# First full version of a fused GLA + forgetting-attention block with DeepNorm, convolution-gated MLP and per-layer embedding gate, using split fp32r matmuls and one shared pool of 8 KiB SBUF slots

A Trainium2 kernel in Tile, reviewed for correctness before it was run.

## The reference

~~~python
import jax, jax.numpy as jnp
from jax import lax
import numpy as np
D_MODEL = 2048
BATCH = 1
SEQ = 256
DEPTH = 1
GLA_HEADS = 4
GLA_DK = D_MODEL // (2 * GLA_HEADS)
GLA_DV = D_MODEL // GLA_HEADS
GLA_RANK = 16
GLA_TAU = 16.0
GLA_CHUNK = 64
FOX_HEADS = 8
FOX_DH = 128
FOX_BLOCK = 128
D_FF = 5632
CONV_W = 3
PLE_DIM = 256
LN_EPS = 1e-5
RMS_EPS = 1e-6
ALPHA = (2 * DEPTH) ** 0.25
BETA = (8 * DEPTH) ** -0.25
GLA_QK = GLA_HEADS * GLA_DK
GLA_V = GLA_HEADS * GLA_DV
FOX_W = FOX_HEADS * FOX_DH
SPLITS = (GLA_QK, GLA_QK, GLA_V, GLA_V, GLA_RANK,
          FOX_W, FOX_W, FOX_W, FOX_HEADS,
          D_MODEL, D_MODEL)
N_IN = sum(SPLITS)
kernel_name = "hybrid_gla_fox_gated_merge_deepnorm"
def layer_norm(x, g, b):
    xf = x.astype(jnp.float32)
    mu = jnp.mean(xf, -1, keepdims=True)
    var = jnp.mean(jnp.square(xf - mu), -1, keepdims=True)
    return ((xf - mu) * lax.rsqrt(var + LN_EPS) * g.astype(jnp.float32)
            + b.astype(jnp.float32)).astype(x.dtype)
def gla_chunked(q, k, v, log_a):
    B, S, H, DK = q.shape
    DV = v.shape[-1]
    n = S // GLA_CHUNK
    def to_chunks(t):
        return t.reshape(B, n, GLA_CHUNK, H, t.shape[-1]).transpose(1, 0, 3, 2, 4)
    qc, kc, vc, gc = (to_chunks(t) for t in (q, k, v, log_a))
    causal = jnp.tril(jnp.ones((GLA_CHUNK, GLA_CHUNK), bool))[:, :, None]
    def step(state, inp):
        qb, kb, vb, gb = inp
        bcum = jnp.cumsum(gb, axis=-2)
        inter = jnp.einsum('bhck,bhkv->bhcv', qb * jnp.exp(bcum), state)
        diff = bcum[..., :, None, :] - bcum[..., None, :, :]
        decay = jnp.exp(jnp.where(causal, diff, -jnp.inf))
        attn = jnp.einsum('bhtk,bhsk,bhtsk->bhts', qb, kb, decay)
        intra = jnp.einsum('bhts,bhsv->bhtv', attn, vb)
        blast = bcum[..., -1:, :]
        state = (jnp.exp(blast[..., 0, :])[..., None] * state
                 + jnp.einsum('bhsk,bhsv->bhkv', kb * jnp.exp(blast - bcum), vb))
        return state, inter + intra
    s0 = jnp.zeros((B, H, DK, DV), jnp.float32)
    _, o = lax.scan(step, s0, (qc, kc, vc, gc))
    return o.transpose(1, 0, 3, 2, 4).reshape(B, S, H, DV)
def fox_attention(q, k, v, log_f):
    B, S, H, Dh = q.shape
    nb = S // FOX_BLOCK
    c = jnp.cumsum(log_f, axis=1).transpose(0, 2, 1)
    qh = q.transpose(0, 2, 1, 3) * (Dh ** -0.5)
    kh = k.transpose(0, 2, 1, 3)
    vh = v.transpose(0, 2, 1, 3)
    qb = qh.reshape(B, H, nb, FOX_BLOCK, Dh).transpose(2, 0, 1, 3, 4)
    cb = c.reshape(B, H, nb, FOX_BLOCK).transpose(2, 0, 1, 3)
    pos_k = jnp.arange(S)
    def block(args):
        i, q_i, c_i = args
        pos_q = i * FOX_BLOCK + jnp.arange(FOX_BLOCK)
        s = (jnp.einsum('bhqd,bhkd->bhqk', q_i, kh)
             + c_i[..., :, None] - c[..., None, :])
        s = jnp.where(pos_k[None, :] <= pos_q[:, None], s, -jnp.inf)
        pr = jax.nn.softmax(s, axis=-1)
        return jnp.einsum('bhqk,bhkd->bhqd', pr, vh)
    o = lax.map(block, (jnp.arange(nb), qb, cb))
    return o.transpose(1, 0, 3, 2, 4).reshape(B, S, H, Dh)
def token_mixers(x, w_in, w_gla_lr, b_gla_lr, gla_norm_g, b_forget,
                 w_branch_gla, w_branch_fox, w_out):
    B, S, _ = x.shape
    f32 = jnp.float32
    proj = x @ w_in
    offsets = np.cumsum(SPLITS)[:-1].tolist()
    gq, gk, gv, gr, glr, fq, fk, fv, ff, ma, mb = jnp.split(proj, offsets, axis=-1)
    q = gq.reshape(B, S, GLA_HEADS, GLA_DK).astype(f32) * (GLA_DK ** -0.5)
    k = gk.reshape(B, S, GLA_HEADS, GLA_DK).astype(f32)
    v = gv.reshape(B, S, GLA_HEADS, GLA_DV).astype(f32)
    log_a = (jax.nn.log_sigmoid((glr @ w_gla_lr + b_gla_lr).astype(f32))
             / GLA_TAU).reshape(B, S, GLA_HEADS, GLA_DK)
    o = gla_chunked(q, k, v, log_a)
    o = o * lax.rsqrt(jnp.mean(o * o, -1, keepdims=True) + RMS_EPS) * gla_norm_g.astype(f32)
    o = (o.reshape(B, S, GLA_V) * jax.nn.silu(gr.astype(f32))).astype(x.dtype)
    y_gla = o @ w_branch_gla
    fqh = fq.reshape(B, S, FOX_HEADS, FOX_DH).astype(f32)
    fkh = fk.reshape(B, S, FOX_HEADS, FOX_DH).astype(f32)
    fvh = fv.reshape(B, S, FOX_HEADS, FOX_DH).astype(f32)
    log_f = jax.nn.log_sigmoid((ff + b_forget).astype(f32))
    of = fox_attention(fqh, fkh, fvh, log_f).reshape(B, S, FOX_W).astype(x.dtype)
    y_fox = of @ w_branch_fox
    merged = jax.nn.sigmoid(ma) * y_gla + jax.nn.sigmoid(mb) * y_fox
    return merged @ w_out
def causal_dwconv(h, w, b):
    S = h.shape[1]
    hp = jnp.pad(h, ((0, 0), (CONV_W - 1, 0), (0, 0)))
    y = b
    for j in range(CONV_W):
        y = y + hp[:, j:j + S, :] * w[j]
    return y
def conv_gated_mlp(x, w_gate, w_up, conv_w, conv_b, w_down):
    g = causal_dwconv(x @ w_gate, conv_w, conv_b)
    h = jax.nn.gelu(g) * (x @ w_up)
    return h @ w_down
def setup_inputs(seed: int = 0) -> dict:
    key = jax.random.key(seed)
    ks = jax.random.split(key, 24)
    f32 = jnp.float32
    def nrm(k, shape, scale):
        return jax.random.normal(k, shape, f32) * scale
    L = DEPTH
    return {
        "x": nrm(ks[0], (BATCH, SEQ, D_MODEL), 1.0),
        "p": nrm(ks[1], (DEPTH, BATCH, SEQ, PLE_DIM), 1.0),
        "w_in": nrm(ks[2], (L, D_MODEL, N_IN), D_MODEL ** -0.5),
        "w_gla_lr": nrm(ks[3], (L, GLA_RANK, GLA_QK), GLA_RANK ** -0.5),
        "b_gla_lr": nrm(ks[4], (L, GLA_QK), 0.1),
        "gla_norm_g": 1.0 + nrm(ks[5], (L, GLA_DV), 0.02),
        "b_forget": jax.random.uniform(ks[6], (L, FOX_HEADS), f32, 1.0, 5.0),
        "w_branch_gla": nrm(ks[7], (L, GLA_V, D_MODEL), GLA_V ** -0.5),
        "w_branch_fox": nrm(ks[8], (L, FOX_W, D_MODEL), FOX_W ** -0.5),
        "w_out": nrm(ks[9], (L, D_MODEL, D_MODEL), BETA * D_MODEL ** -0.5),
        "ln1_g": 1.0 + nrm(ks[10], (L, D_MODEL), 0.02),
        "ln1_b": nrm(ks[11], (L, D_MODEL), 0.02),
        "w_gate": nrm(ks[12], (L, D_MODEL, D_FF), D_MODEL ** -0.5),
        "w_up": nrm(ks[13], (L, D_MODEL, D_FF), D_MODEL ** -0.5),
        "conv_w": nrm(ks[14], (L, CONV_W, D_FF), CONV_W ** -0.5),
        "conv_b": nrm(ks[15], (L, D_FF), 0.02),
        "w_down": nrm(ks[16], (L, D_FF, D_MODEL), BETA * D_FF ** -0.5),
        "ln2_g": 1.0 + nrm(ks[17], (L, D_MODEL), 0.02),
        "ln2_b": nrm(ks[18], (L, D_MODEL), 0.02),
        "w_ple_gate": nrm(ks[19], (L, D_MODEL, D_MODEL), D_MODEL ** -0.5),
        "w_ple_proj": nrm(ks[20], (L, PLE_DIM, D_MODEL), BETA * PLE_DIM ** -0.5),
    }
def reference(x, p, w_in, w_gla_lr, b_gla_lr, gla_norm_g, b_forget,
              w_branch_gla, w_branch_fox, w_out, ln1_g, ln1_b,
              w_gate, w_up, conv_w, conv_b, w_down, ln2_g, ln2_b,
              w_ple_gate, w_ple_proj):
    for i in range(DEPTH):
        mix = token_mixers(x, w_in[i], w_gla_lr[i], b_gla_lr[i], gla_norm_g[i],
                           b_forget[i], w_branch_gla[i], w_branch_fox[i], w_out[i])
        x = layer_norm(ALPHA * x + mix, ln1_g[i], ln1_b[i])
        ffn = conv_gated_mlp(x, w_gate[i], w_up[i], conv_w[i], conv_b[i], w_down[i])
        x = layer_norm(ALPHA * x + ffn, ln2_g[i], ln2_b[i])
        x = x + jax.nn.sigmoid(x @ w_ple_gate[i]) * (p[i] @ w_ple_proj[i])
    return x
_drawn_inputs = setup_inputs
def setup_inputs(seed=0):
    import zlib
    import numpy as np
    out = dict(_drawn_inputs(seed))
    spreads = {}
    factors = {'w_gla_lr': 3.426,
     'b_gla_lr': 8.0,
     'gla_norm_g': 8.0,
     'ln1_g': 2.847,
     'ln1_b': 2.868,
     'conv_b': 8.0,
     'ln2_g': 2.95,
     'ln2_b': 2.962}
    for name, (base, spread) in spreads.items():
        noise = np.random.default_rng([zlib.crc32(name.encode()), seed]).standard_normal(out[name].shape)
        drawn = base * np.exp(spread * noise) if base else spread * noise
        out[name] = __import__('jax').numpy.asarray(drawn.astype(out[name].dtype))
    for name, factor in factors.items():
        out[name] = (out[name] * factor).astype(out[name].dtype)
    return out
~~~

## The kernel

A first version; none has passed the check yet.

The kernel runs the whole layer for 256 tokens in one launch, streaming every large weight as 1 MiB units. It splits weights and activations into fp32r high and low parts, so three fast products stand in for an fp32 matmul. Gated linear attention is computed as a masked 256-token score matrix, built from a binary hierarchy of decay levels whose exponents never go positive. The attention mixers are generators pulled between weight units, so their small work fills gaps in the projection stream.

~~~python
from contextlib import ExitStack
import numpy as np
import concourse.bass as bass
import concourse.tile as tile
from concourse import mybir
from concourse._compat import with_exitstack
F32 = mybir.dt.float32
F32R = mybir.dt.float32r
U8 = mybir.dt.uint8
AF = mybir.ActivationFunctionType
ALU = mybir.AluOpType
AX = mybir.AxisListType
PSUM = bass.MemoryType.PSUM
DRAM = bass.MemoryType.DRAM
P = 128
D = 2048
S = 256
DFF = 5632
NF = DFF // P
H = 4
DK = 256
FH = 8
TAU = 16.0
ALPHA = 2 ** 0.25
LN_EPS = 1e-5
RMS_EPS = 1e-6
NEG = -1.0e30
MS = 72
FROW = 32
OROW = 64
OFF = dict(gq=0, gk=1024, gv=2048, gr=4096, glr=6144, fq=6160, fk=7184, fv=8208,
           ff=9232, ma=9240, mb=11288)
@with_exitstack
def tile_block(ctx: ExitStack, tc: tile.TileContext, wu, wsm, xT_in, x_in, pT_in, wlr,
               chan, gnorm, lng, ident_in, mask_in, cmask_in, sel_in, out):
    nc = tc.nc
    cst = ctx.enter_context(tc.tile_pool(name="cst", bufs=1))
    ring = ctx.enter_context(tc.tile_pool(name="ring", bufs=4))
    big = ctx.enter_context(tc.tile_pool(name="big", bufs=15))
    sm = ctx.enter_context(tc.tile_pool(name="sm", bufs=2))
    early = ctx.enter_context(ExitStack())
    ec = early.enter_context(tc.tile_pool(name="ec", bufs=1))
    pmm = ctx.enter_context(tc.tile_pool(name="pmm", bufs=6, space=PSUM))
    pmx = ctx.enter_context(tc.tile_pool(name="pmx", bufs=2, space=PSUM))
    dr = ctx.enter_context(tc.tile_pool(name="dr", bufs=1, space=DRAM))
    def s8(shape, dt=F32, name=None):
        return big.tile(shape, dt, tag="S8", name=name)
    def t1(name):
        return sm.tile([P, 256], F32, tag="t1", bufs=6, name=name)
    def t2(name):
        return sm.tile([P, 512], F32, tag="t2", bufs=6, name=name)
    def mmtile(name):
        return pmm.tile([P, 512], F32, tag="mm", name=name)
    def mxtile(name):
        return pmx.tile([P, 512], F32, tag="mx", name=name)
    def copy(o, i, scale=1.0):
        nc.scalar.activation(o, i, AF.Copy, bias=0.0, scale=scale)
    ctx.enter_context(tc.manual_schedule(engines={mybir.EngineType.SP}))
    nc.scalar.preload_act_table_set("natural_log_exp_and_others")
    n_prep = [0]
    ready = {}
    def prep():
        u = n_prep[0]
        n_prep[0] += 1
        raw = ring.tile([P, 2048], F32, tag="raw", bufs=3, name=f"raw{u}")
        nc.sync.dma_start(raw, wu[u])
        his, los = [], []
        for h in range(2):
            src = raw[:, h * 1024:(h + 1) * 1024]
            hi = ring.tile([P, 1024], F32R, tag="hi", name=f"hi{u}_{h}")
            copy(hi, src)
            lo = ring.tile([P, 1024], F32R, tag="lo", name=f"lo{u}_{h}")
            nc.vector.tensor_tensor(lo, src, hi.bitcast(F32), ALU.subtract)
            his.append(hi)
            los.append(lo)
        ready[u] = (his, los)
    n_used = [0]
    NU = wu.shape[0]
    def unit():
        u = n_used[0]
        n_used[0] += 1
        while n_prep[0] < min(NU, u + 2):
            prep()
        return ready.pop(u)
    xT = []
    for g in range(4):
        t = s8([P, 4, 512], F32R, name=f"xT{g}")
        xT.append(t)
    for g in range(4):
        raw = ring.tile([P, 4, 256], F32, tag="raw", bufs=3, name=f"xraw{g}")
        nc.sync.dma_start(raw, xT_in[:, 4 * g:4 * g + 4, :])
        copy(xT[g][:, :, 0:256], raw)
        nc.vector.tensor_tensor(xT[g][:, :, 256:512], raw,
                                xT[g][:, :, 0:256].bitcast(F32), ALU.subtract)
    chn = cst.tile([P, chan.shape[1]], F32, name="chn")
    nc.sync.dma_start(chn, chan)
    c_blr, c_bf = 0, 8
    c_g1, c_b1, c_g2, c_b2 = 9, 25, 41, 57
    c_cw = 73
    c_cb = c_cw + 3 * NF
    ident = cst.tile([P, P], F32, name="ident")
    nc.sync.dma_start(ident, ident_in)
    mask = ec.tile([P, 8, 256], U8, name="mask")
    maskf = ring.tile([P, 8, P], F32, tag="raw", bufs=3, name="maskf")
    nc.sync.dma_start(maskf, mask_in)
    for t in range(2):
        nc.gpsimd.tensor_copy(mask[:, :, t * P:t * P + P], maskf)
    cmask = ec.tile([P, 384], F32, name="cmask")
    nc.sync.dma_start(cmask, cmask_in)
    sel = ec.tile([MS, FH], F32, name="sel")
    nc.sync.dma_start(sel, sel_in)
    gnb = ec.tile([P, 512], F32, name="gnb")
    nc.sync.dma_start(gnb, gnorm.broadcast_to([P, 512]))
    reset = ec.tile([P, 512], F32, name="reset")
    nc.gpsimd.memset(reset, 1.0)
    nc.gpsimd.memset(reset.rearrange("p (a b) -> p a b", b=128)[:, :, 0:1], 0.0)
    def w_unit(ps, hi, lo, act, kts, first, last, hoff=0):
        n = len(kts)
        for i, kt in enumerate(kts):
            a = act[kt // 4]
            w0 = (hoff + i) * P
            nc.tensor.matmul(ps, lhsT=hi[i // 8 if hoff == 0 else 0][:, w0 % 1024:w0 % 1024 + P],
                             rhs=a[:, kt % 4, :], start=first and i == 0, stop=False)
            nc.tensor.matmul(ps[:, 256:512],
                             lhsT=lo[i // 8 if hoff == 0 else 0][:, w0 % 1024:w0 % 1024 + P],
                             rhs=a[:, kt % 4, 0:256], start=False, stop=last and i == n - 1)
    def comb(ps, o, scale=1.0, m=P):
        tmp = t1("tmp")
        copy(tmp[:m], ps[:m, 256:512], scale)
        if scale == 1.0:
            nc.vector.tensor_tensor(o, ps[:m, 0:256], tmp[:m], ALU.add)
        else:
            nc.vector.scalar_tensor_tensor(o, ps[:m, 0:256], scale, tmp[:m],
                                           ALU.mult, ALU.add)
    def x_mm(banks, w, act, kt, toks, first, last):
        hi, lo = w
        a = act[kt // 4]
        for t in toks:
            ah = a[:, kt % 4, t * P:t * P + P]
            al = a[:, kt % 4, 256 + t * P:256 + t * P + P]
            for c in range(2):
                nc.tensor.matmul(banks[t][c], lhsT=ah, rhs=hi[:, c * 512:c * 512 + 512],
                                 start=first, stop=False)
            for c in range(2):
                nc.tensor.matmul(banks[t][c], lhsT=ah, rhs=lo[:, c * 512:c * 512 + 512],
                                 start=False, stop=False)
            for c in range(2):
                nc.tensor.matmul(banks[t][c], lhsT=al, rhs=hi[:, c * 512:c * 512 + 512],
                                 start=False, stop=last)
    mixers = []
    def pull(n):
        for _ in range(n):
            while mixers:
                try:
                    next(mixers[0])
                    break
                except StopIteration:
                    mixers.pop(0)
    def x_half(name, act, K, evac, pulls=1, split_tail=False):
        banks = [[mmtile(f"{name}_{t}{c}") for c in range(2)] for t in range(2)]
        n = K // 2
        main = n - 2 if split_tail else n
        for i in range(main):
            hi, lo = unit()
            for j in range(2):
                kt = 2 * i + j
                x_mm(banks, (hi[j], lo[j]), act, kt, (0, 1), kt == 0, kt == K - 1)
            pull(pulls)
        if split_tail:
            us = [unit(), unit()]
            for t in range(2):
                for i in range(2):
                    hi, lo = us[i]
                    for j in range(2):
                        kt = 2 * (main + i) + j
                        x_mm(banks, (hi[j], lo[j]), act, kt, (t,), False, kt == K - 1)
                for c in range(2):
                    evac(t, c, banks[t][c])
            return
        for t in range(2):
            for c in range(2):
                evac(t, c, banks[t][c])
    smr = ring.tile([P, 16, MS], F32, tag="raw", bufs=3, name="smr")
    nc.sync.dma_start(smr, wsm)
    smh, sml = [], []
    for h in range(2):
        src = smr[:, 8 * h:8 * h + 8, :]
        hi = ring.tile([P, 8, MS], F32R, tag="hi", name=f"smh{h}")
        copy(hi, src)
        lo = ring.tile([P, 8, MS], F32R, tag="lo", name=f"sml{h}")
        nc.vector.tensor_tensor(lo, src, hi.bitcast(F32), ALU.subtract)
        smh.append(hi)
        sml.append(lo)
    ps = mmtile("ps_sm")
    for kt in range(16):
        a = xT[kt // 4]
        nc.tensor.matmul(ps[:MS], lhsT=smh[kt // 8][:, kt % 8, :], rhs=a[:, kt % 4, :],
                         start=kt == 0, stop=False)
        nc.tensor.matmul(ps[:MS, 256:512], lhsT=sml[kt // 8][:, kt % 8, :],
                         rhs=a[:, kt % 4, 0:256], start=False, stop=kt == 15)
    smT = t1("smT")[:MS]
    comb(ps, smT, m=MS)
    wlrt = s8([16, 1024], name="wlrt")
    nc.sync.dma_start(wlrt, wlr)
    def log_sigmoid(z, o, m, n):
        az = t2("az")
        nc.scalar.activation(az[:m, :n], z, AF.Abs, bias=0.0, scale=1.0)
        nc.scalar.activation(az[:m, :n], az[:m, :n], AF.Exp, bias=0.0, scale=-1.0)
        nc.scalar.activation(az[:m, :n], az[:m, :n], AF.Ln, bias=1.0, scale=1.0)
        nc.vector.scalar_tensor_tensor(o, z, 0.0, az[:m, :n], ALU.min, ALU.subtract)
    fL = ec.tile([MS, 256], F32, name="fL")
    fR = ec.tile([MS, 256], F32, name="fR")
    nc.gpsimd.memset(fL, 0.0)
    nc.gpsimd.memset(fR, 0.0)
    nc.gpsimd.memset(fL[OROW:OROW + 8], 1.0)
    nc.gpsimd.memset(fR[FROW:FROW + 8], 1.0)
    zf = t2("zf")
    nc.vector.tensor_scalar(zf[:MS, :256], smT, chn[:MS, c_bf:c_bf + 1], None, ALU.add)
    log_sigmoid(zf[:MS, :256], zf[:MS, 256:512], MS, 256)
    ones = t1("ones")
    nc.gpsimd.memset(ones, 1.0)
    nc.vector.tensor_tensor_scan(zf[:MS, :256], ones[:MS], zf[:MS, 256:512], 0.0,
                                 ALU.mult, ALU.add)
    nc.vector.tensor_copy(fL[FROW:FROW + 8], zf[FROW:FROW + 8, :256])
    nc.vector.tensor_scalar(fR[OROW:OROW + 8], zf[OROW:OROW + 8, :256], -1.0, None, ALU.mult)
    gq, gk, gb = [s8([P, H, 512], name=n) for n in ("gq", "gk", "gb")]
    def gla_gates(h):
        psg = mxtile(f"psg{h}")
        for c in range(2):
            n = (2 * h + c) * P
            nc.tensor.matmul(psg[:, c * 256:c * 256 + 256], lhsT=wlrt[:, n:n + P],
                             rhs=smT[0:16, :], start=True, stop=True)
        z = t2("z")
        for c in range(2):
            nc.scalar.activation(z[:, c * 256:c * 256 + 256], psg[:, c * 256:c * 256 + 256],
                                 AF.Identity, scale=1.0,
                                 bias=chn[:, c_blr + 2 * h + c:c_blr + 2 * h + c + 1])
        g = t2("g")
        log_sigmoid(z, g, P, 512)
        nc.vector.tensor_tensor_scan(gb[:, h, :], reset, g, 0.0,
                                     ALU.mult, ALU.add)
    def gates_gen():
        for h in range(H):
            gla_gates(h)
            yield
    mixers.append(gates_gen())
    fq = s8([P, 8, 256], name="fq")
    fk = s8([P, 8, 256], name="fk")
    fv = s8([P, 2, 1024], name="fv")
    for nm, dst, sc in (("fq", fq, P ** -0.5), ("fk", fk, 1.0)):
        for n in range(8):
            hi, lo = unit()
            ps = mmtile(f"ps{nm}{n}")
            w_unit(ps, hi, lo, xT, range(16), True, True)
            comb(ps, dst[:, n, :], sc)
            pull(1)
    def ev_fv(t, c, ps):
        copy(fv[:, t, c * 512:c * 512 + 512], ps)
    x_half("fv", xT, 16, ev_fv)
    while mixers:
        pull(1)
    nc.scalar.preload_act_table_set("exp_and_others")
    ofT = [s8([P, 4, 512], F32R, name=f"ofT{i}") for i in range(2)]
    def fox_gen():
        for h in range(FH):
            rh = t1("rh")[:MS]
            nc.vector.tensor_scalar(rh, fR, sel[:, h:h + 1], None, ALU.mult)
            pl = mxtile(f"pl{h}")
            for t, (o, n) in enumerate(((0, 128), (128, 256))):
                nc.tensor.matmul(pl[:, o:o + n], lhsT=fq[:, h, t * P:t * P + P],
                                 rhs=fk[:, h, 0:n], start=True, stop=False)
                nc.tensor.matmul(pl[:, o:o + n], lhsT=fL[:, t * P:t * P + P],
                                 rhs=rh[:, 0:n], start=False, stop=True)
            lg = t2("lg")[:, 0:384]
            nc.vector.tensor_tensor(lg, pl[:, 0:384], cmask, ALU.add)
            st = sm.tile([P, 8], F32, tag="fst", name="fst")
            nc.vector.tensor_reduce(st[:, 0:1], lg[:, 0:128], AX.X, ALU.max, negate=True)
            nc.vector.tensor_reduce(st[:, 1:2], lg[:, 128:384], AX.X, ALU.max, negate=True)
            yield
            for t, (o, n) in enumerate(((0, 128), (128, 256))):
                nc.scalar.activation(lg[:, o:o + n], lg[:, o:o + n], AF.Exp,
                                     bias=st[:, t:t + 1], scale=1.0,
                                     accum_out=st[:, 2 + t:3 + t])
            nc.vector.reciprocal(st[:, 4:6], st[:, 2:4])
            for t, (o, n) in enumerate(((0, 128), (128, 256))):
                nc.vector.tensor_scalar(lg[:, o:o + n], lg[:, o:o + n], st[:, 4 + t:5 + t],
                                        None, ALU.mult)
            pt = mxtile(f"pt{h}")
            for i in range(3):
                nc.tensor.transpose(pt[:, i * P:i * P + P], lg[:, i * P:i * P + P], ident)
            pts = t2("pts")[:, 0:384]
            copy(pts, pt[:, 0:384])
            yield
            po = mxtile(f"po{h}")
            nc.tensor.matmul(po[:, 0:256], lhsT=fv[:, 0, h * P:h * P + P], rhs=pts[:, 0:256],
                             start=True, stop=False)
            nc.tensor.matmul(po[:, 128:256], lhsT=fv[:, 1, h * P:h * P + P],
                             rhs=pts[:, 256:384], start=False, stop=True)
            dst = ofT[h // 4][:, h % 4, :]
            copy(dst[:, 0:256], po[:, 0:256])
            nc.vector.tensor_tensor(dst[:, 256:512], po[:, 0:256],
                                    dst[:, 0:256].bitcast(F32), ALU.subtract)
            yield
    mixers.append(fox_gen())
    for nm, dst, sc in (("q", gq, 1.0 / 16.0), ("k", gk, 1.0)):
        for n in range(8):
            hi, lo = unit()
            ps = mmtile(f"ps{nm}{n}")
            w_unit(ps, hi, lo, xT, range(16), True, True)
            h, c = n // 2, n % 2
            comb(ps, dst[:, h, c * 256:c * 256 + 256], sc)
            pull(2)
    while mixers:
        pull(1)
    at = {}
    kq = s8([P, 4, 512], name="kq")
    nc.gpsimd.memset(kq, 0.0)
    kd, qd = [kq[:, i, :] for i in (0, 1)], [kq[:, i, :] for i in (2, 3)]
    at_all = s8([P, H, 384], name="at")
    nc.gpsimd.memset(at_all, 0.0)
    def a_gen():
        it = 0
        for h in range(H):
            q = gq[:, h, :]
            k = gk[:, h, :]
            b = gb[:, h, :]
            A = at[h] = at_all[:, h, :]
            for lev in range(9):
                if lev == 0:
                    kk, qq = k, q
                else:
                    L = 1 << lev
                    h2 = L // 2
                    kk, qq = kd[it % 2], qd[it % 2]
                    it += 1
                    v = lambda t: t.rearrange("p (n l) -> p n l", l=L)
                    e = t2("e")
                    mid = v(b)[:, :, h2 - 1:h2]
                    if lev < 8:
                        nc.vector.tensor_tensor(v(e), v(b), mid.broadcast_to([P, 512 // L, L]),
                                                ALU.subtract)
                        up = v(e)[:, :, h2:L]
                    else:
                        nc.vector.tensor_tensor(v(e)[:, :, 0:h2], v(b)[:, :, 0:h2],
                                                mid.broadcast_to([P, 2, h2]), ALU.subtract)
                        up = v(b)[:, :, h2:L]
                    nc.scalar.activation(v(e)[:, :, h2:L], up, AF.Exp, bias=0.0,
                                         scale=1.0 / TAU)
                    nc.scalar.activation(v(e)[:, :, 0:h2], v(e)[:, :, 0:h2], AF.Exp, bias=0.0,
                                         scale=-1.0 / TAU)
                    nc.vector.tensor_tensor(v(qq)[:, :, h2:L], v(q)[:, :, h2:L],
                                            v(e)[:, :, h2:L], ALU.mult)
                    nc.vector.tensor_tensor(v(kk)[:, :, 0:h2], v(k)[:, :, 0:h2],
                                            v(e)[:, :, 0:h2], ALU.mult)
                    yield
                pa = mxtile(f"pa{h}_{lev}")
                if lev < 8:
                    for t in range(2):
                        for c in range(2):
                            o = c * 256 + t * P
                            nc.tensor.matmul(pa[:, t * P:t * P + P], lhsT=kk[:, o:o + P],
                                             rhs=qq[:, o:o + P], start=c == 0, stop=c == 1)
                    nc.vector.copy_predicated(A[:, 0:256], mask[:, lev, :], pa[:, 0:256])
                else:
                    for c in range(2):
                        o = c * 256
                        nc.tensor.matmul(pa[:, 0:P], lhsT=kk[:, o:o + P],
                                         rhs=qq[:, o + P:o + 2 * P], start=c == 0, stop=c == 1)
                    copy(A[:, 256:384], pa[:, 0:P])
                yield
    mixers.append(a_gen())
    vg = [s8([P, 2, 2, 512], name=f"vg{h}") for h in range(H)]
    for nh in range(2):
        def ev_v(t, c, ps, nh=nh):
            copy(vg[2 * nh + c][:, 0, t, :], ps)
        x_half(f"gv{nh}", xT, 16, ev_v, pulls=2)
    for nh in range(2):
        def ev_r(t, c, ps, nh=nh):
            th = t2("th")
            nc.scalar.activation(th, ps, AF.Tanh, bias=0.0, scale=0.5)
            nc.vector.scalar_tensor_tensor(th, th, 1.0, ps, ALU.add, ALU.mult)
            nc.vector.scalar_tensor_tensor(vg[2 * nh + c][:, 1, t, :], th, 0.5, gnb,
                                           ALU.mult, ALU.mult)
        x_half(f"gr{nh}", xT, 16, ev_r, pulls=2)
    oT = [None] * H
    def o_gen():
        for h in range(H):
            oT[h] = s8([P, 4, 512], F32R, name=f"oT{h}")
            for t in range(2):
                po = mxtile(f"go{h}_{t}")
                if t == 0:
                    nc.tensor.matmul(po, lhsT=at[h][:, 0:128], rhs=vg[h][:, 0, 0, :],
                                     start=True, stop=True)
                else:
                    nc.tensor.matmul(po, lhsT=at[h][:, 256:384], rhs=vg[h][:, 0, 0, :],
                                     start=True, stop=False)
                    nc.tensor.matmul(po, lhsT=at[h][:, 128:256], rhs=vg[h][:, 0, 1, :],
                                     start=False, stop=True)
                sq = t2("sq")
                st = sm.tile([P, 2], F32, tag="gst", name="gst")
                nc.scalar.activation(sq, po, AF.Square, bias=0.0, scale=1.0,
                                     accum_out=st[:, 0:1])
                nc.vector.tensor_scalar(st[:, 0:1], st[:, 0:1], 1.0 / 512, RMS_EPS,
                                        ALU.mult, ALU.add)
                nc.gpsimd.tensor_tensor(st[:, 1:2], st[:, 0:1], mhalf, ALU.pow)
                og = t2("og")
                nc.vector.scalar_tensor_tensor(og, po, st[:, 1:2], vg[h][:, 1, t, :],
                                               ALU.mult, ALU.mult)
                yield
                pt = mxtile(f"gt{h}_{t}")
                for i in range(4):
                    nc.tensor.transpose(pt[:, i * P:i * P + P], og[:, i * P:i * P + P], ident)
                split_T(pt, oT[h], t)
                yield
    mhalf = cst.tile([P, 1], F32, name="mhalf")
    nc.gpsimd.memset(mhalf, -0.5)
    def split_T(pt, dst, t):
        p3 = pt.rearrange("p (k t) -> p k t", t=P)
        hi = dst[:, :, t * P:t * P + P]
        copy(hi, p3)
        nc.vector.tensor_tensor(dst[:, :, 256 + t * P:256 + t * P + P], p3,
                                hi.bitcast(F32), ALU.subtract)
    mixers.append(o_gen())
    sg = [s8([P, 8, 256], name=f"sg{i}") for i in range(4)]
    for n in range(32):
        hi, lo = unit()
        ps = mmtile(f"psm{n}")
        w_unit(ps, hi, lo, xT, range(16), True, True)
        dst = sg[n // 8][:, n % 8, :]
        comb(ps, dst)
        nc.scalar.activation(dst, dst, AF.Tanh, bias=0.0, scale=0.5)
        pull(1)
    while mixers:
        pull(1)
    early.close()
    late = ctx.enter_context(tc.tile_pool(name="late", bufs=1))
    mT = [s8([P, 4, 512], F32R, name=f"mT{i}") for i in range(4)]
    fhl = None
    for n in range(16):
        hi, lo = unit()
        psa = mmtile(f"psa{n}")
        w_unit(psa, hi, lo, oT, range(16), True, True)
        if n % 2 == 0:
            fhl = unit()
        psb = mmtile(f"psb{n}")
        j = n % 2
        w_unit(psb, fhl[0][j:j + 1], fhl[1][j:j + 1], ofT, range(8), True, True)
        ya = t1("ya")
        yb = t1("yb")
        comb(psa, ya)
        comb(psb, yb)
        nc.vector.scalar_tensor_tensor(ya, sg[n // 8][:, n % 8, :], 1.0, ya,
                                       ALU.add, ALU.mult)
        nc.vector.scalar_tensor_tensor(yb, sg[2 + n // 8][:, n % 8, :], 1.0, yb,
                                       ALU.add, ALU.mult)
        nc.vector.tensor_tensor(ya, ya, yb, ALU.add)
        dst = mT[n // 4][:, n % 4, :]
        copy(dst[:, 0:256], ya, 0.5)
        nc.vector.scalar_tensor_tensor(dst[:, 256:512], ya, 0.5, dst[:, 0:256].bitcast(F32),
                                       ALU.mult, ALU.subtract)
    x1d = dr.tile([2, P, 2048], F32, name="x1d")
    ppd = dr.tile([2, P, 2048], F32, name="ppd")
    def ln_out(zs, stats, t, act_out, cg, cb, nm):
        z = zs[t]
        mv = sm.tile([P, 4], F32, tag="mv", name="mv")
        nc.vector.bn_aggr(mv[:, 0:2], stats[t])
        nc.vector.tensor_scalar(mv[:, 2:3], mv[:, 1:2], LN_EPS, None, ALU.add)
        nc.gpsimd.tensor_tensor(mv[:, 3:4], mv[:, 2:3], mhalf, ALU.pow)
        for g in range(4):
            zc = z[:, g * 512:g * 512 + 512]
            nc.vector.tensor_scalar(zc, zc, mv[:, 0:1], mv[:, 3:4], ALU.subtract, ALU.mult)
            pt = mxtile(f"pt{nm}{t}{g}")
            for i in range(4):
                nc.tensor.transpose(pt[:, i * P:i * P + P], zc[:, i * P:i * P + P], ident)
            y = t2("lny").rearrange("p (k t) -> p k t", t=P)
            for i in range(4):
                kt = 4 * g + i
                nc.scalar.activation(y[:, i, :], pt[:, i * P:i * P + P], AF.Identity,
                                     scale=chn[:, cg + kt:cg + kt + 1],
                                     bias=chn[:, cb + kt:cb + kt + 1])
            hi = act_out[g][:, :, t * P:t * P + P]
            copy(hi, y)
            nc.vector.tensor_tensor(act_out[g][:, :, 256 + t * P:256 + t * P + P], y,
                                    hi.bitcast(F32), ALU.subtract)
    def residual(name, act, K, xres, zs, stats):
        for nh in range(2):
            def ev(t, c, ps, nh=nh):
                g = 2 * nh + c
                zc = zs[t][:, g * 512:g * 512 + 512]
                nc.vector.scalar_tensor_tensor(zc, xres[t][:, g * 512:g * 512 + 512], ALPHA,
                                               ps, ALU.mult, ALU.add)
                nc.vector.bn_stats(stats[t][:, g, :], zc)
            x_half(f"{name}{nh}", act, K, ev, pulls=0, split_tail=nh == 1)
    def affine(zs, li, keep):
        gb_ = [s8([P, 2048], name=f"lnb{li}{i}") for i in range(2)]
        for i in range(2):
            nc.sync.dma_start(gb_[i], lng[2 * li + i].broadcast_to([P, 2048]))
        for t in range(2):
            for g in range(4):
                zc = zs[t][:, g * 512:g * 512 + 512]
                nc.vector.tensor_tensor(zc, zc, gb_[0][:, g * 512:g * 512 + 512], ALU.mult)
                nc.vector.tensor_tensor(zc, zc, gb_[1][:, g * 512:g * 512 + 512], ALU.add)
    pTs = late.tile([P, 2, 512], F32R, name="pTs")
    pT = t2("pTr").rearrange("p (k t) -> p k t", t=S)
    nc.sync.dma_start(pT, pT_in)
    copy(pTs[:, :, 0:256], pT)
    nc.vector.tensor_tensor(pTs[:, :, 256:512], pT, pTs[:, :, 0:256].bitcast(F32), ALU.subtract)
    def ple_proj(half):
        hi, lo = unit()
        banks = [[mmtile(f"pp{half}{t}{c}") for c in range(2)] for t in range(2)]
        for kt in range(2):
            x_mm(banks, (hi[kt], lo[kt]), [pTs], kt, (0, 1), kt == 0, kt == 1)
        for t in range(2):
            for c in range(2):
                o = t2("ppo")
                copy(o, banks[t][c])
                nc.gpsimd.dma_start(ppd[t, :, half * 1024 + c * 512:half * 1024 + c * 512 + 512], o)
    xr = [s8([P, 2048], name=f"xr{t}") for t in range(2)]
    z1 = [s8([P, 2048], name=f"z1{t}") for t in range(2)]
    st1 = [sm.tile([P, 4, 6], F32, tag=f"st1{t}", bufs=1, name=f"st1{t}") for t in range(2)]
    for t in range(2):
        nc.sync.dma_start(xr[t], x_in[t])
    residual("wo", mT, 16, xr, z1, st1)
    x1T = [s8([P, 4, 512], F32R, name=f"x1T{g}") for g in range(4)]
    for t in range(2):
        ln_out(z1, st1, t, x1T, c_g1, c_b1, "l1")
    ple_proj(0)
    affine(z1, 0, True)
    for t in range(2):
        nc.gpsimd.dma_start(x1d[t], z1[t])
    nc.scalar.preload_act_table_set("gelu_apprx_tanh_and_others")
    gp = [late.tile([P, 258], F32, name=f"gp{i}") for i in range(2)]
    for i in range(2):
        nc.gpsimd.memset(gp[i][:, 0:2], 0.0)
    hT = [None] * 11
    for n in range(NF):
        if n % 4 == 0:
            hT[n // 4] = s8([P, 4, 512], F32R, name=f"hT{n // 4}")
        hi, lo = unit()
        psg = mmtile(f"psg{n}")
        w_unit(psg, hi, lo, x1T, range(16), True, True)
        g = gp[n % 2]
        comb(psg, g[:, 2:258])
        cw = [chn[:, c_cw + j * NF + n:c_cw + j * NF + n + 1] for j in range(3)]
        y = t1("yc")
        nc.vector.tensor_scalar(y, g[:, 2:258], cw[2], chn[:, c_cb + n:c_cb + n + 1],
                                ALU.mult, ALU.add)
        nc.vector.scalar_tensor_tensor(y, g[:, 1:257], cw[1], y, ALU.mult, ALU.add)
        nc.vector.scalar_tensor_tensor(y, g[:, 0:256], cw[0], y, ALU.mult, ALU.add)
        nc.scalar.activation(y, y, AF.Gelu_apprx_tanh, bias=0.0, scale=1.0)
        hi, lo = unit()
        psu = mmtile(f"psu{n}")
        w_unit(psu, hi, lo, x1T, range(16), True, True)
        u = t1("up")
        comb(psu, u)
        nc.vector.tensor_tensor(y, y, u, ALU.mult)
        dst = hT[n // 4][:, n % 4, :]
        copy(dst[:, 0:256], y)
        nc.vector.tensor_tensor(dst[:, 256:512], y, dst[:, 0:256].bitcast(F32), ALU.subtract)
    x1 = [s8([P, 2048], name=f"x1{t}") for t in range(2)]
    z2 = [s8([P, 2048], name=f"z2{t}") for t in range(2)]
    st2 = [sm.tile([P, 4, 6], F32, tag=f"st2{t}", bufs=1, name=f"st2{t}") for t in range(2)]
    for t in range(2):
        nc.sync.dma_start(x1[t], x1d[t])
    residual("dn", hT, NF, x1, z2, st2)
    x2T = [s8([P, 4, 512], F32R, name=f"x2T{g}") for g in range(4)]
    for t in range(2):
        ln_out(z2, st2, t, x2T, c_g2, c_b2, "l2")
    ple_proj(1)
    affine(z2, 1, False)
    pp = [s8([P, 2048], name=f"pps{t}") for t in range(2)]
    for t in range(2):
        nc.sync.dma_start(pp[t], ppd[t])
    for nh in range(2):
        def ev_o(t, c, ps, nh=nh):
            o = nh * 1024 + c * 512
            th = t2("tho")
            nc.scalar.activation(th, ps, AF.Tanh, bias=0.0, scale=0.5)
            nc.vector.scalar_tensor_tensor(th, th, 1.0, pp[t][:, o:o + 512], ALU.add, ALU.mult)
            r = t2("res")
            nc.vector.scalar_tensor_tensor(r, th, 0.5, z2[t][:, o:o + 512], ALU.mult, ALU.add)
            nc.sync.dma_start(out[t, :, o:o + 512], r)
        x_half(f"pg{nh}", x2T, 16, ev_o, pulls=0, split_tail=nh == 1)
    assert n_used[0] == NU, (n_used[0], NU)
def _wst(w):
    k, n = w.shape
    kt, nt = k // P, n // P
    per = 2048 // (kt * P)
    a = w.reshape(kt, P, nt // per, per, P).transpose(2, 1, 3, 0, 4)
    return a.reshape(nt // per, P, 2048)
def _xst(w):
    k, n = w.shape
    a = w.reshape(k // 256, 2, P, n // 1024, 1024).transpose(3, 0, 2, 1, 4)
    return a.reshape((k // 256) * (n // 1024), P, 2048)
def _chan(v):
    return v.reshape(-1, P).T
def _layout(i):
    w_in = i["w_in"][0]
    c = lambda nm, n: w_in[:, OFF[nm]:OFF[nm] + n]
    bg, bf = _wst(i["w_branch_gla"][0]), _wst(i["w_branch_fox"][0])
    br = []
    for n in range(16):
        br.append(bg[n:n + 1])
        if n % 2 == 0:
            br.append(bf[n // 2:n // 2 + 1])
    gu = np.stack([_wst(i["w_gate"][0]), _wst(i["w_up"][0])], 1).reshape(2 * NF, P, 2048)
    pj = _xst(i["w_ple_proj"][0])
    wu = np.concatenate(
        [_wst(c("fq", 1024)), _wst(c("fk", 1024)), _xst(c("fv", 1024)), _wst(c("gq", 1024)),
         _wst(c("gk", 1024)), _xst(c("gv", 2048)), _xst(c("gr", 2048)),
         _wst(c("ma", 2048)), _wst(c("mb", 2048))] + br
        + [_xst(i["w_out"][0]), pj[0:1], gu, _xst(i["w_down"][0]), pj[1:2],
           _xst(i["w_ple_gate"][0])], 0)
    ws = np.zeros((D, MS), np.float32)
    ws[:, 0:16] = c("glr", 16)
    ws[:, FROW:FROW + 8] = c("ff", 8)
    ws[:, OROW:OROW + 8] = c("ff", 8)
    wsm = ws.reshape(16, P, MS).transpose(1, 0, 2)
    x = i["x"][0]
    bfo = np.zeros((P, 1), np.float32)
    bfo[FROW:FROW + 8, 0] = i["b_forget"][0]
    bfo[OROW:OROW + 8, 0] = i["b_forget"][0]
    chan = np.concatenate(
        [_chan(i["b_gla_lr"][0]), bfo, _chan(i["ln1_g"][0]), _chan(i["ln1_b"][0]),
         _chan(i["ln2_g"][0]), _chan(i["ln2_b"][0])]
        + [_chan(i["conv_w"][0][j]) for j in range(3)] + [_chan(i["conv_b"][0])], 1)
    lng = np.stack([i["ln1_g"], i["ln1_b"], i["ln2_g"], i["ln2_b"]])
    s = np.arange(P)[:, None]
    t = np.arange(P)[None, :]
    masks = [s == t]
    for lev in range(1, 8):
        L = 1 << lev
        masks.append((s // L == t // L) & (s % L < L // 2) & (t % L >= L // 2))
    mask = np.stack(masks, 1).astype(np.float32)
    caus = np.where(np.arange(P)[None, :] <= np.arange(P)[:, None], 0.0, NEG).astype(np.float32)
    cmask = np.concatenate([caus, np.zeros((P, P), np.float32), caus], 1)
    sel = np.zeros((MS, FH), np.float32)
    for h in range(FH):
        sel[FROW + h, h] = 1.0
        sel[OROW + h, h] = 1.0
    return dict(wu=wu, wsm=wsm, xT=x.T.reshape(16, P, S).transpose(1, 0, 2),
                x=x.reshape(2, P, D), pT=i["p"][0, 0].T.reshape(2, P, S).transpose(1, 0, 2),
                wlr=i["w_gla_lr"][0], chan=chan, gnorm=i["gla_norm_g"], lng=lng,
                ident=np.eye(P, dtype=np.float32), mask=mask, cmask=cmask, sel=sel)
def kernel(**inputs):
    import concourse.bacc as _bacc
    from concourse.bass_utils import run_bass_kernel_spmd as _run
    host = _layout({k: np.asarray(v) for k, v in inputs.items()})
    nc = _bacc.Bacc("TRN2", target_bir_lowering=False, num_devices=1)
    arrays, args = {}, []
    for name, a in host.items():
        a = np.ascontiguousarray(a)
        arrays[f"in_{name}_dram"] = a
        args.append(nc.dram_tensor(f"in_{name}_dram", a.shape, mybir.dt.from_np(a.dtype),
                                   kind="ExternalInput").ap())
    o = nc.dram_tensor("out_0_dram", (2, P, D), F32, kind="ExternalOutput").ap()
    with tile.TileContext(nc) as tc:
        tile_block(tc, *args, o)
    r = _run(nc, [arrays], core_ids=[0])
    return r.results[0]["out_0_dram"].reshape(1, S, D)
~~~

## The check

The check is the build for the chip, then a run in the instruction-level simulator with its race detector on. The run must end, and the outputs must be finite and agree with the reference within bounds. The ways it can end:

A. it passes
B. a data race: two accesses to the same memory (SBUF, PSUM or DRAM) that nothing orders, a PSUM bank conflict among them
C. a semaphore race: a wait that different increments can meet, or an increment or clear that is not ordered with a wait and can change what the wait sees
D. deadlock or hang: instructions wait on each other for ever, whether the build finds the cycle, the simulator stops, or the run times out
E. NaN or inf turns up in an output or on the way
F. wrong values: finite, but they differ from the reference by more than the check allows
G. a read of memory that was never written or still holds another tile's data, or an access out of bounds
H. the build refuses the kernel: no space, an operand or instruction that the hardware rules do not allow, or a check of the builder such as low-precision accumulation
I. the chip stops the program with an error

## The review, before the run

**Slots of tag S8 (15).** This is the tightest count.
- While `gr` runs, the live tiles are xT 4, gq/gk/gb 3, ofT 2, kq, at and vg 4, which is exactly 15.
- `a_gen` yields 17 times per head, 68 in all. The gv and gr halves pull 64, so levels 7 and 8 of head 3 are still open when `comb(ps, dst)` first writes sg0.
- sg0 is therefore a sixteenth tile. It waits for gq, gk, gb or kq, whose last readers come later in the code.
- Those readers need only a t2 slot, an mx bank and operands already present. None needs sg0, a later S8 tile or a later SP transfer, so the scheduler can run them first. This is a stall, not a cycle.
- Afterwards sg and oT arrive as vg is freed, peaking at 15 when oT3 is written.
- The MLP holds x1T 4 + hT 11 = 15. The `x1` loads wait on SP for x1T, whose last matmuls use units already loaded ahead of them in SP order.

**Ring.** `hi` and `lo` have 4 slots, which is two units. In `split_tail` the second `unit()` prepares a third unit before the tail matmuls. That unit waits for the tail, and the tail does not need it. In the merge loop `fhl` keeps one half over an odd trip, and the next unit only waits.

**SBUF bytes per partition.** ring 57344, big 122880, sm about 19008, cst about 1568, ec 9760. The sum is about 210560, against the roughly 208 KiB (212992) that the Trainium skill's SBUF page gives. `late` needs about 6.1 KiB and opens after `early.close()`; no ec tile is used later.

**PSUM.** 6 + 2 one-bank tiles make 8 banks.
- `w_unit` starts over 512 columns and accumulates `lo` into 256:512, where the bits are already set. Only that half receives `stop`. The skill's PSUM page says the last flag has no effect on hardware.
- Groups sharing a bank (`psg`, `pl`, `pa`) run one after another, so a later start clears bits but no data that is still accumulating.
- The fox `po` adds its second product over 128:256, which the first product wrote.

**Uninitialised reads.**
- `kq` and `at_all` are zeroed first. Stale halves of kd/qd are finite and masked out by `copy_predicated`.
- Level 8 writes both halves of `e`.
- fL and fR are zeroed on all 72 rows.
- `gp` columns 0:2 are zeroed and 2:258 are written on every trip.

**GLA mathematics.** `reset` restarts the scan every 128 tokens. Levels 1–7 use a midpoint within the block. Level 8 uses b[127] for the keys and the block-1 sum for the queries. Every used exponent is at most 0. Each pair s < t falls in exactly one level, and level 0 is the diagonal.

**Fox.** FROW gives +c_i and OROW gives −c_j. The three 128-column pieces agree among logits, `cmask`, transposes and the value products.

**Layout.** The OFF values equal the cumulative splits. Unit order matches consumption, including `br` (bg, bf, bg) and the two `pj` units. chan columns 9/25/41/57/73 agree. The convolution taps use columns 2, 1 and 0 with weights 2, 1 and 0. Sigmoid through tanh carries its 0.5 in each use.

**Ordering.** All semaphores are generated. SP stays in program order, and no SP transfer waits on a later one. x1d and ppd are DRAM tiles, written from the GpSimd queue and read on SP with tracked dependences.

**Numerics.** Only lo·lo is dropped. Scores, gates and value products are plain fp32. Softmax subtracts its row maximum.

**Least trust.** The sg0 allocation comes first. After it come the forms only the builder can confirm: the GpSimd `ALU.pow`, the uint8 predicate, and closing `ec` while the PSUM pools opened after it remain open.

A 0.57, B 0.03, C 0.01, D 0.11, E 0.02, F 0.08, G 0.03, H 0.14, I 0.01

Forecast: A

## The result

The version passed the check.

## Why

The run shows a pass. The reasons below come from counting through the code. No variant was run, so each "would have broken" is marked not run.

**S8 slots, the tightest place.** With `bufs=15`, the live tiles when the `ma`/`mb` loop begins are xT 4, gq, gk and gb 3, ofT 2, kq 1, `at_all` 1 and vg 4: fifteen.
- `a_gen` has 17 yields per head, 68 in all. The four gv and gr halves pull 4 × 8 × 2 = 64, so levels 7 and 8 of head 3 remain.
- The waiter comes first in code: trip n = 0 writes sg0 through `comb(ps, dst)`, before its own `pull(1)`.
- The holders' last readers come after it. The pull of trip 2 builds the level 8 operands from gq, gk and gb, and the pull of trip 3 runs the level 8 matmuls that read kq.
- Those readers need t2 slots and mx banks, none of which sg0 holds. Only SP is in the `manual_schedule` set, so the vector work of levels 7 and 8 may go ahead of the blocked add.
- Naming the Vector engine in that set would put the add into sg0 before the work that frees its slot, which is a cycle (not run).
- Later, oT0 to oT3 are first written in trips 5, 9, 13 and 17. vg0, vg1 and vg2 have their last readers in the pulls of trips 6, 10 and 14. The count reaches 15 again at oT3 and goes no higher.

**SP order.** The `x1` loads wait for x1T slots. The last up-projection unit precedes them in SP order, and so does the one unit that `min(NU, u + 2)` prepares ahead. What they wait for therefore needs no later transfer.

**Shared PSUM banks.** A start clears the written-bits of the whole bank, in the 32-partition quadrants it writes, but leaves the data. In `pa` the nest is `for t`, then `for c`, so a group finishes before the next starts. Swapping the loops would let the t = 1 start clear the t = 0 bits. On the chip, the c = 1 product of t = 0 would then overwrite, and that block's scores would lose half of the key dimension (not run). `w_unit` starts once over 512 columns, so its `lo` products into 256:512 find the bits set.

**Decay.** `reset` restarts the scan at each 128-token block. Level 8 takes `up = v(b)[:, :, h2:L]` with no subtraction, which is right only because of that restart. A scan that ran on from block 0 into block 1 would add block 0's whole decay to every cross-block exponent (not run). Query halves have b − mid ≤ 0 (at level 8, b ≤ 0) with scale `1.0 / TAU`, and key halves have b − mid ≥ 0 with `-1.0 / TAU`. All exponents in use stay at or below 0.

**Stale halves.** kd and qd keep values from earlier levels in the unwritten half. `nc.gpsimd.memset(kq, 0.0)` covers the first use, and `copy_predicated` with the level's mask discards those products. At level 8 the matmuls read only the halves just written.

**Weight order.** `_layout` emits units in the order in which the code calls `unit()`, and `assert n_used[0] == NU` checks the total.

**Not settled.** One passing run does not show which slot sg0 received, how long it waited, the error against the bounds, or how many SBUF bytes were left. It also shows the GpSimd `ALU.pow`, the uint8 predicate and the early close of `ec` accepted only in the form used here.

## On a chip

The Trainium skill's ScalarE page says that the engine evaluates table fits with a generation budget of 400 ULP for exp, and that a function missing from the active table set gives a wrong result without a fault. A chip run would therefore still have to confirm the accuracy of the many Exp, Ln, Tanh and Gelu passes and the three explicit table preloads. Whether the simulator rounds float32r products and the GpSimd `pow` as the silicon does rests on nothing shown.

## The review in hindsight

The forecast was right. The deciding step was the sg0 count: fifteen live tiles, 64 pulls against 68 yields, then the check that the later readers need "none" of sg0, a later S8 tile or a later SP transfer. That turned a slot request that looks circular into "a stall, not a cycle".

One closing line was stated more firmly than it was shown. "SP stays in program order, and no SP transfer waits on a later one" was worked out for the `x1` loads and, in the Ring paragraph, for the weight units of the split tail and the merge loop. The `xr`, `lnb` and `pp` loads and the stores to `out` also sit on SP and wait for slots or computed data. The lines do close it. For example, the stores in `ev_o` of the first `pg` half wait on units loaded before them. In the split tail, both `us` units are prepared before any `evac`.

The shared-bank paragraph likewise says the groups "run one after another" without quoting the loop nest that makes it so. Neither gap changed the answer. The review did not say what its 0.14 on a build refusal was for; the forms named under least trust were all accepted.

## What to carry to other kernels

When one pool tag serves many phases, count its live tiles at each first write, and count generator pulls against yields to find which readers still lie ahead in code order. For a tile that waits for later readers, check that those readers need nothing it holds, nothing computed from it and no later tile of its tag, and that none of them sits behind the blocked write on an engine kept in code order. Where several accumulation groups share a PSUM bank, read the loop nest to confirm that each group ends before the next start, because a start clears the written-bits of the whole bank in every quadrant it writes.
